# A change to a kernel

A Trainium2 kernel in raw Bass. Each change is traced through the code before it is run; then its result is given, and at the end why.

## The inputs

From the reference program:

~~~python
D_MODEL = 1024
BATCH = 1
SEQ = 256
DEPTH = 2
HEAD_DIM = 64
MIX_WIDTH = D_MODEL
DIFF_WIDTH = MIX_WIDTH // 2
MOBA_WIDTH = MIX_WIDTH - DIFF_WIDTH
DIFF_HEADS = DIFF_WIDTH // (2 * HEAD_DIM)
DIFF_V_DIM = 2 * HEAD_DIM
MOBA_HEADS = MOBA_WIDTH // HEAD_DIM
PROJ_WIDTH = 3 * DIFF_WIDTH + 3 * MOBA_WIDTH
N_BIAS_HEADS = DIFF_HEADS + MOBA_HEADS
D_FF = ((8 * D_MODEL // 3 + 127) // 128) * 128
CONV_WIDTH = 3
DIFF_Q_BLOCK = 128
MOBA_BLOCK = 256
MOBA_TOPK = 3
MOBA_Q_CHUNK = 64
REL_BUCKETS = 32
REL_MAX_EXACT = REL_BUCKETS // 2
REL_MAX_DISTANCE = 1024
NORM_EPS = 1e-6
GRID_W = 64
CTX_LEN = 256
MIX_WIDTH_2 = D_MODEL
A_HEADS = MIX_WIDTH_2 // (2 * HEAD_DIM)
A_WIDTH = A_HEADS * HEAD_DIM
DECAY_LORA = 64
ICLR_LORA = 64
GATE_LORA = 128
B_HEADS = MIX_WIDTH_2 // (2 * HEAD_DIM)
B_KV_HEADS = 2
WINDOW = 128
BLOCK = 128
C_HEADS = MIX_WIDTH_2 // (2 * HEAD_DIM)
NA_KH = 8
NA_KW = 16
NA_QC = 16
NA_KC = 32
D_HEADS = MIX_WIDTH_2 // (2 * HEAD_DIM)
D_KV_HEADS = 2
def setup_inputs(seed=0):
    out = dict(first_inputs(seed))
    for name, value in second_inputs(seed + 1).items():
        if name != "x":
            out[name + "_2"] = value
    return out
def setup_inputs(seed=0):
    import zlib
    import numpy as np
    out = dict(_drawn_inputs(seed))
    spreads = {}
    factors = {'ln_attn_g': 3.881,
     'qk_norm_g': 5.699,
     'diff_subln_g': 6.801,
     'ln_ffn_g': 4.736,
     'conv_b': 4.69,
     'g_post_mix_2': 13.652,
     'g_pre_ff_2': 11.17,
     'g_post_ff_2': 16.459,
     'a_w2_2': 22.273,
     'a_a0_2': 6.065,
     'a_gn_w_2': 24.531,
     'a_gn_b_2': 56.944,
     'b_sink_2': 45.798,
     'c_rpb_2': 10.391,
     'd_q_gain_2': 8.0,
     'd_k_gain_2': 8.0,
     'a_k_k_2': 2.757,
     'a_r_k_2': 4.145}
    for name, (base, spread) in spreads.items():
        noise = np.random.default_rng([zlib.crc32(name.encode()), seed]).standard_normal(out[name].shape)
        drawn = base * np.exp(spread * noise) if base else spread * noise
        out[name] = __import__('jax').numpy.asarray(drawn.astype(out[name].dtype))
    for name, factor in factors.items():
        out[name] = (out[name] * factor).astype(out[name].dtype)
    return out
~~~

## The kernel

This version passes the check below. Parts that the changes do not touch are left out, as marked.

~~~python
import math
from contextlib import ExitStack
import numpy as np
import concourse.bass as bass
from concourse import mybir
F32 = mybir.dt.float32
U8 = mybir.dt.uint8
R32 = mybir.dt.float32r
ALU = mybir.AluOpType
ACT = mybir.ActivationFunctionType
AX_X = mybir.AxisListType.X
P = 128
# ... lines 13 to 17 left out
HD = 64
# ... lines 19 to 27 left out
AT = A_IN // P
# ... lines 29 to 38 left out
HIGH = 3
# ... lines 40 to 101 left out
def first_and_second_block(nc, I, consts, out):
    with ExitStack() as ctx:
# ... lines 104 to 124 left out
        arena = sb("arena", [P, n_arena + (HIGH + RAW) * SLOT])
# ... lines 126 to 166 left out
        def col(name, i=0, n=1):
            if name == "conv_w":
                return pcol[:, 4 + i // P, i % P:i % P + n]
            g, r = param_at[name]
            return pcol[:, g, r + i:r + i + n]
        acc_at, tr_at, sc_at = {}, {}, {}
        fills = [0, 0, 0]
        def stage(key, acc=0, tr=0, sc=0):
# ... lines 175 to 178 left out
        acc_full, tr_full, sc_full = sem("acc_full"), sem("tr_full"), sem("sc_full")
# ... lines 180 to 182 left out
        POOLS = {"acc": (banks, acc_full, acc_drained), "tr": (trs, tr_full, tr_drained), "sc": (scs, sc_full, sc_drained)}
        def bank(pool, f):
            return POOLS[pool][0][f % len(POOLS[pool][0])]
        def claim(pe, pool, f):
            b, _, drained = POOLS[pool]
            if f >= len(b):
                pe.wait_ge(drained[f % len(b)], f // len(b))
            return b[f % len(b)]
# ... lines 191 to 202 left out
        chunk_at = {}
# ... lines 204 to 278 left out
        def ahead_act(act, g):
            g = min(g, chunk_at["out2_0"] - 1) if held[0] else g
            while splits["high"] < len(split_chunks) and split_chunks[splits["high"]] <= g:
                n = splits["high"]
                c = split_chunks[n]
                wait_landed(act, c)
                if n >= HIGH:
                    act.wait_ge(*release[split_chunks[n - HIGH]])
                act.activation(r32(high_slot(c)[:, 0:size(c)]), raw_slot(c)[:, 0:size(c)], ACT.Copy).then_inc(high_made, 1)
                splits["high"] += 1
        def ahead_dve(dve, g):
            g = min(g, chunk_at["out2_0"] - 1) if held[1] else g
            while splits["low"] < len(split_chunks) and split_chunks[splits["low"]] <= g:
                n = splits["low"]
                c = split_chunks[n]
                dve.wait_ge(high_made, n + 1)
                w = raw_slot(c)[:, 0:size(c)]
                dve.tensor_tensor(r32(w), w, r32(high_slot(c)[:, 0:size(c)]), ALU.subtract).then_inc(split_made, 1)
                splits["low"] += 1
# ... lines 298 to 432 left out
        dve_chain = sem("dve_chain")
        chain = [0]
        def link(dve, ins):
            chain[0] += 1
            ins.then_inc(dve_chain, 1)
            dve.wait_ge(dve_chain, chain[0])
# ... lines 439 to 522 left out
        def tok_gemm(pe, key, f, kts, blocks, lhsT, ready=None):
            g = chunk_at[key]
            for tts in blocks:
                for k0 in range(0, kts, 4):
# ... lines 527 to 530 left out
                    for n, tt in enumerate(tts):
# ... lines 532 to 535 left out
                        if k0 + kn == kts:
                            ins.then_inc(acc_full, 1)
# ... lines 538 to 552 left out
        def feat_gemm(pe, key, f, n, rhs):
            for i in range(n):
# ... lines 555 to 561 left out
                ins.then_inc(acc_full, 1)
# ... lines 563 to 565 left out
        class Attention:
# ... lines 567 to 595 left out
            def scores(self, pe, u):
                for m, f in enumerate(self.banks_of(u)):
                    ps = claim(pe, "acc", f)
                    pe.matmul(ps[:, 0:self.width(u)], self.q(u, m), self.k(u, m), start=True, stop=True).then_inc(acc_full, 1)
# ... lines 600 to 728 left out
        def param_dmas(eng, groups, landed):
            eng.wait_ge(params_cleared, 2 if groups[-1] else 1)
            for g in groups:
                r = 0
                for name, n in PARAM_GROUPS[g]:
# ... lines 734 to 736 left out
                    if name in HALF_ROWS:
                        eng.dma_start(prow[r:r + n, g, :].rearrange("n (two c) -> n two c", two=2),
                                      flat.rearrange("(n c) -> n c", c=HD).unsqueeze(1).broadcast_to([n, 2, HD])).then_inc(landed, 16)
# ... lines 740 to 767 left out
        def setup_pe(pe):
            pe.wait_ge(ident_landed, 16)
            pe.wait_ge(params_landed, 16 * len(PARAM_GROUPS[0]))
            pe.transpose(claim(pe, "tr", tr_at["params"])[:, 0:P], prow[:, 0, :], ident).then_inc(tr_full, 1)
# ... lines 772 to 779 left out
        def setup_bias_pe(pe):
# ... lines 781 to 783 left out
            pe.matmul(claim(pe, "acc", f)[:, 0:10], ones[0:1, :], lprod[0:1, 0:10], start=True, stop=True).then_inc(acc_full, 1)
            pe.wait_ge(first_landed, 32)
            f = acc_at["t5"]
            pe.matmul(claim(pe, "acc", f)[0:N_BIAS, 0:384], relb[0:REL_BUCKETS, :], first_const("bucket_hot")[0:REL_BUCKETS, :],
                      start=True, stop=True).then_inc(acc_full, 1)
        def t5_pe(pe):
            pe.wait_ge(t5_landed, 16)
            for i in range(N_BIAS // 2):
                ps = claim(pe, "acc", acc_at["t5_rows"] + i)
                pe.matmul(ps[:, :], first_const("flip"), hankel[:, 2 * i:2 * i + 2, :], start=True, stop=True).then_inc(acc_full, 1)
# ... lines 794 to 819 left out
            dve.tensor_scalar(neg_sink[:, :], bcast[:, 2:10], -1.0, None, ALU.mult).then_inc(drain("acc", acc_at["bcast"]), 1)
            f = acc_at["t5"]
            dve.tensor_copy(t5_vec[0:N_BIAS, :], filled(dve, "acc", f)[0:N_BIAS, 0:384]).then_inc(drain("acc", f), 1)
        def t5_dve(dve):
# ... lines 824 to 826 left out
            for i in range(N_BIAS // 2):
                ps = filled(dve, "acc", f + i)
                dve.tensor_tensor(t5_bias[:, 2 * i:2 * i + 2, :], ps[:, :].rearrange("p (a b) -> p a b", a=2),
                                  first_const("causal").unsqueeze(1).broadcast_to([P, 2, SEQ]), ALU.add)\
                   .then_inc(drain("acc", f + i), 1)
        def setup_bias_act(act):
# ... lines 833 to 835 left out
            act.activation(silu_c[:, :, 0], col("c_2", 0, KT), ACT.Silu)
            act.activation(silu_c[:, :, 1], col("c_ctx_2", 0, KT), ACT.Silu).then_inc(silu_ready, 1)
        mod_ready = sem("mod_ready")
        def ada_pe(pe, att, i):
# ... lines 840 to 842 left out
            ps = claim(pe, "sc", att.ada_fill(i))
# ... lines 844 to 854 left out
        def ada_turn(pe, att, i):
            wait_drained(pe, "sc", att.ada_fill(i))
            ps = claim(pe, "tr", att.ada_tr[i])
# ... lines 858 to 860 left out
        def ada_dve(dve, att, i):
            l, c = att.ada[i] // N_ADA, att.ada[i] % N_ADA
            ps = filled(dve, "tr", att.ada_tr[i])
            dve.tensor_tensor(mod[:, l, 4 * c:4 * c + 4, :], ps[:, 0:8].rearrange("p (a b) -> p a b", a=4),
                              col("b_ada_2", 6 * KT * l + 4 * c, 4).unsqueeze(2).broadcast_to([P, 4, 2]), ALU.add)\
               .then_inc(drain("tr", att.ada_tr[i]), 1)
        def ada_gains(dve, att, l):
            wait_drained(dve, "tr", att.ada_tr[att.ada.index(N_ADA * (l + 1) - 1)])
            for w, (pre, post) in enumerate([("g_pre_mix_2", "g_post_mix_2"), ("g_pre_ff_2", "g_post_ff_2")]):
                scale, gate = mod[:, l, (3 * w + 1) * KT:(3 * w + 2) * KT, :], mod[:, l, (3 * w + 2) * KT:(3 * w + 3) * KT, :]
                dve.scalar_tensor_tensor(mod_gain[:, l, w], scale, 1.0, col(pre, KT * l, KT).unsqueeze(2).broadcast_to([P, KT, 2]),
                                         ALU.add, ALU.mult)
                dve.tensor_tensor(mod_gate[:, l, w], gate, col(post, KT * l, KT).unsqueeze(2).broadcast_to([P, KT, 2]),
# ... lines 874 to 878 left out
        def qkv_pe(pe, l):
            norm_wait(pe, ("attn", l))
            g = chunk_at[("qkv", l)]
            for cb in range(6):
                f = acc_at[("qkv", l)] + 2 * cb
                for k0 in (0, 4):
                    w = parts(pe, g)
                    g += 1
                    for tt in range(TT):
                        ps = claim(pe, "acc", f + tt) if k0 == 0 else bank("acc", f + tt)
# ... lines 889 to 891 left out
                        if k0:
                            ins.then_inc(acc_full, 1)
                    if k0 == 0:
                        ins.then_inc(chunk_read, 1)
                if cb in PREV:
                    for tt in range(TT):
# ... lines 898 to 900 left out
                        ps = claim(pe, "tr", t)
# ... lines 902 to 908 left out
        def qkv_act(act, l):
            g = chunk_at[("qkv", l)]
            for cb in range(6):
                ahead_act(act, g + 2 * cb + HIGH)
# ... lines 913 to 922 left out
                ahead_act(act, g + 2 * cb + 1 + HIGH)
                if cb in PREV and QK[PREV[cb]] % 2 == 1:
                    for tt in range(TT):
                        t, ps, dst = qk_turned(act, l, 2 * QK[PREV[cb]] + tt)
                        act.activation(dst, ps, ACT.Identity, scale=col("qk_norm_g", 4 * l + QK[PREV[cb]])).then_inc(drain("tr", t), 1)
# ... lines 928 to 932 left out
        def qkv_dve(dve, l):
            g = chunk_at[("qkv", l)]
            for cb in range(6):
                ahead_dve(dve, g + 2 * cb + HIGH)
                if cb in QK:
                    for tt in range(TT):
# ... lines 939 to 941 left out
                        link(dve, dve.tensor_reduce(qk_ss[:, c:c + 8], sq[:, tt, :].rearrange("p (h e) -> p h e", e=HD), AX_X, ALU.add))
                        dve.tensor_scalar(qk_ms[:, c:c + 8], qk_ss[:, c:c + 8], 1.0 / HD, EPS, ALU.mult, ALU.add).then_inc(qk_mean, 1)
                    for tt in range(TT):
# ... lines 945 to 950 left out
                        dve.tensor_tensor(qn[:, tt, :].rearrange("p (h e) -> p h e", e=HD),
                                          bank("acc", f)[:, :].rearrange("p (h e) -> p h e", e=HD),
                                          qk_rs[:, c:c + 8].unsqueeze(2).broadcast_to([P, 8, HD]), ALU.mult).then_inc(drain("acc", f), 1)
                if cb in PREV and QK[PREV[cb]] % 2 == 0:
                    for tt in range(TT):
                        t, ps, dst = qk_turned(dve, l, 2 * QK[PREV[cb]] + tt)
                        dve.tensor_scalar(dst, ps, col("qk_norm_g", 4 * l + QK[PREV[cb]]), SCALE, ALU.mult, ALU.mult).then_inc(drain("tr", t), 1)
                ahead_dve(dve, g + 2 * cb + 1 + HIGH)
# ... lines 959 to 987 left out
        def subnorm_dve(dve, l, att):
            def hook(u):
# ... lines 990 to 992 left out
                if u == 15:
# ... lines 994 to 997 left out
                    for qt in range(TT):
                        y = y1[:, qt, 0:512].rearrange("p (h e) -> p h e", e=P)
                        dve.tensor_tensor(y, y, rs[:, qt, :].unsqueeze(2).broadcast_to([P, 4, P]), ALU.mult).then_inc(sub_scaled, 1)
# ... lines 1001 to 1004 left out
        def yT1_pe(pe, l, att):
# ... lines 1006 to 1008 left out
            for g in range(4):
                f = tr_at[("yT1", l)] + g
                ps = claim(pe, "tr", f)
# ... lines 1012 to 1037 left out
        def add_dve(dve, key, kts):
# ... lines 1039 to 1043 left out
                    dve.tensor_tensor(x, x, ps[:, :], ALU.add).then_inc(drain("acc", f), 1)
            tok_walk(dve, ahead_dve, key, kts, 2, add, last=False)
        conv_scaled, act_done, g_full, g_high, g_done = (
            sem("conv_scaled"), sem("act_done"), sem("g_full"), sem("g_high"), sem("g_done"))
        def up1_pe(pe, l):
            norm_wait(pe, ("ffn", l))
            for i in range(FT):
                w = parts(pe, chunk_at[("up1", l)] + i)
                f = acc_at[("up1", l)] + i
                ps = claim(pe, "acc", f)
# ... lines 1054 to 1057 left out
                ins.then_inc(acc_full, 1)
        def conv_col(l, j, i, s):
            return col("conv_w", (l * CONV + j) * 2 * FT + s * FT + i)
        def up1_act(act, l):
            for i in range(FT + 2):
                n = FT * l + i
                if i < FT:
# ... lines 1065 to 1067 left out
                    for s in range(2):
                        act.activation(conv[:, i % 2, s, :], ps[:, s * SEQ:(s + 1) * SEQ], ACT.Identity,
                                       bias=col("conv_b", l * 2 * FT + s * FT + i), scale=conv_col(l, 2, i, s)).then_inc(conv_scaled, 1)
# ... lines 1071 to 1076 left out
                if i < FT:
                    ahead_act(act, chunk_at[("up1", l)] + i + HIGH)
        def up1_dve(dve, l):
            for i in range(FT):
# ... lines 1081 to 1083 left out
                for j, back in ((1, 1), (0, 2)):
# ... lines 1085 to 1087 left out
                    if j:
                        link(dve, ins)
                ins.then_inc(drain("acc", f), 1)
                ahead_dve(dve, chunk_at[("up1", l)] + i + HIGH)
# ... lines 1092 to 1109 left out
        pA = r2.take(AT, S2)
# ... lines 1111 to 1123 left out
        rr, kf, vf = pA[:, 0:4, :], pA[:, 4:8, :], pA[:, 8:12, :]
# ... lines 1125 to 1127 left out
        lc, kka, kd = [None] * 2, [None] * 2, [None] * 2
        r3 = Region(at_rwkv, slots=HIGH + RAW)
        lc[0] = r3.take(4, S2)
        kd[0] = r3.take(4, S2)
        lc[1] = r3.take(4, S2)
        kka[1] = r3.take(4, S2)
        kka[0] = yT[0][:, 0:4, :]
        kd[1] = kf
# ... lines 1136 to 1138 left out
        for d, sc_ in enumerate(scans):
# ... lines 1140 to 1148 left out
            sc_.x = r.take(4, P) if d else pA[:, 13, :].rearrange("p (j c) -> p j c", j=4)
# ... lines 1150 to 1160 left out
        r3 = Region(at_made, slots=HIGH + RAW)
        lora = r3.take(2, 512)
        sig = r3.take(2, S2)
        iclr = r3.take(2, S2)
        g2 = pA[:, 12, :]
# ... lines 1166 to 1196 left out
        def projA_act(act):
            act.wait_ge(shift_mid_set, 1)
            for i in range(AT):
                f = acc_at["projA"] + i
                act.activation(pA[:, i, :], filled(act, "acc", f)[:, :], ACT.Identity,
                               scale=shift_mid[:, i:i + 1]).then_inc(shift_scaled, 1)
                if i % 2 == 1 or i == AT - 1:
                    ahead_act(act, chunk_at["projA"] + i // 2 + HIGH)
            for i, func in ((12, ACT.Tanh), (14, ACT.Sigmoid)):
                wait_drained(act, "acc", acc_at["projA"] + i)
                act.activation(pA[:, i, :], pA[:, i, :], func).then_inc(lora_in, 1)
        def projA_dve(dve):
            prev, nxt = col("a_mu_prev_2", 0, AT), col("a_mu_next_2", 0, AT)
            link(dve, dve.tensor_tensor(shift_mid[:, :], prev, nxt, ALU.add))
            dve.tensor_scalar(shift_mid[:, :], shift_mid[:, :], -1.0, 1.0, ALU.mult, ALU.add).then_inc(shift_mid_set, 1)
            for i in range(AT):
# ... lines 1213 to 1215 left out
                p = pA[:, i, :].rearrange("p (s t) -> p s t", s=2)
                link(dve, dve.scalar_tensor_tensor(p[:, :, 1:], ps[:, :, 0:SEQ - 1], col("a_mu_prev_2", i), p[:, :, 1:], ALU.mult, ALU.add))
                dve.scalar_tensor_tensor(p[:, :, 0:SEQ - 1], ps[:, :, 1:], col("a_mu_next_2", i), p[:, :, 0:SEQ - 1],
                                         ALU.mult, ALU.add).then_inc(drain("acc", f), 1)
                if i % 2 == 1 or i == AT - 1:
                    ahead_dve(dve, chunk_at["projA"] + i // 2 + HIGH)
# ... lines 1222 to 1225 left out
        def rope(dve, x, heads, tt, tmp, done, count):
# ... lines 1227 to 1230 left out
            dve.tensor_tensor(t0.rearrange("p (h e) -> p h e", h=heads), x.rearrange("p (h e) -> p h e", h=heads),
                              cos.unsqueeze(1).broadcast_to([P, heads, HD]), ALU.mult)
            for b in range(2):
                ins = dve.tensor_tensor(ts[:, :, :, b, :], xs[:, :, :, 1 - b, :],
                                        ss[:, :, b, :].unsqueeze(1).broadcast_to([P, heads, 2, 16]), ALU.mult)
            link(dve, ins)
            dve.tensor_tensor(x, t0, t1, ALU.add).then_inc(done, 1)
            dve.wait_ge(done, count)
        def projB_pe(pe):
            tok_gemm(pe, "projB", acc_at["projB"], KT, [ALL] * 2, lambda kt, tt: both(uT, lambda v: v[:, kt, tt * P:(tt + 1) * P]))
            for tt in ALL:
# ... lines 1242 to 1245 left out
                for x, n, f in ((q_tok, 4, 2 * tt), (k_tok, 2, 2 * tt + 1)):
                    ps = claim(pe, "tr", tr_at["projB"] + f)
# ... lines 1248 to 1250 left out
        def dup_heads(ps, n=2):
            return ps.rearrange("p (k e) -> p k e", k=2).unsqueeze(2).broadcast_to([P, 2, n, HD])
        def projB_act(act):
# ... lines 1254 to 1262 left out
            tok_walk(act, ahead_act, "projB", KT, 2, qkv)
# ... lines 1264 to 1270 left out
        def projB_dve(dve):
            tok_walk(dve, ahead_dve, "projB", KT, 2)
# ... lines 1273 to 1296 left out
        def yTB_pe(pe, atts):
# ... lines 1298 to 1300 left out
            for tt in ALL:
                f = tr_at["yTB"] + tt
                ps = claim(pe, "tr", f)
# ... lines 1304 to 1318 left out
        kk_squared, kk_rn, kk_wide, kk_done = sem("kk_squared"), sem("kk_rn"), sem("kk_wide"), sem("kk_done")
        bd_cleared = sem("bd_cleared")
        cum_done, decay_ready, prep_done = sem("cum_done"), sem("decay_ready"), sem("prep_done")
        l_mid, l_end, l_step, f_step = ([stats(4 * NCH) for _ in range(2)] for _ in range(4))
        kk_ss, kk_rs = stats(4 * 8), stats(4 * 8)
        by_chunk = lambda v: v.rearrange("p (j c) -> p j c", j=4)
        ORDER = [list(range(NCH)), [3, 2, 1, 0, 7, 6, 5, 4]]
        def kk_dve(dve):
            projA_wait(dve)
            for j in range(4):
# ... lines 1329 to 1336 stand in the diff
                ps = filled(dve, "tr", f)
                if j == 0:
                    dve.wait_ge(kk_done, 4)
                dve.tensor_tensor(kk[:, j, :], kk[:, j, :], ps[:, :], ALU.mult).then_inc(drain("tr", f), 1)
        def kk_act(act):
            for j in range(4):
                act.wait_ge(kk_done, j + 1)
                act.activation(lc[0][:, j, :], kk[:, j, :], ACT.Square).then_inc(kk_squared, 1)
        def kk_pe(pe):
            f = acc_at["kk"]
            ps = claim(pe, "acc", f)
            for j in range(4):
                pe.wait_ge(kk_squared, j + 1)
                for tt in ALL:
# ... lines 1351 to 1358 stand in the diff
                    c = 8 * tt + 2 * j
                    ins = pe.transpose(ps[:, tt * P:(tt + 1) * P], wide[:, c * HD:(c + 2) * HD], ident)
                ins.then_inc(tr_full, 1)
        def kk_pool(pool):
            wait_drained(pool, "acc", acc_at["kk"])
            pool.tensor_tensor(kk_rs[:, :], kk_ss[:, :], half[:, :], ALU.pow).then_inc(kk_rn, 1)
            for q in scans:
                for x in (q.ar_bd[:, :, :, :], q.bh_bd[:, :, :], q.kh_bd[:, :, :], q.y[:, :, :]):
                    pool.memset(x, 0.0).then_inc(bd_cleared, 1)
            pool.wait_ge(bd_cleared, 8)
# ... lines 1369 to 1383 stand in the diff
                if m >= 2:
                    act.wait_ge(prep_done, m - 1)
                    act.wait_ge(kka_done, m - 1)
                for i, (x, b) in enumerate(((sig, "a_w0_2"), (iclr, "a_a0_2"))):
                    f = prep_fill(d, j, i)
                    act.activation(x[:, j % 2, :], filled(act, "acc", f)[:, :], ACT.Sigmoid, bias=col(b, m)).then_inc(drain("acc", f), 1)
# ... lines 1390 to 1393 left out
        def prep_pool(pool):
            for j in (2, 3):
                wait_drained(pool, "tr", tr_at["kk"] + j)
            for m in range(8):
                d, j = divmod(m, 4)
                wait_drained(pool, "acc", prep_fill(d, j, 1))
                pool.tensor_tensor(kka[d][:, j, :], kk[:, j, :], iclr[:, j % 2, :], ALU.mult).then_inc(kka_done, 1)
            for d in range(2):
# ... lines 1402 to 1410 stand in the diff
                x, t = lc[d][:, j, :], sig[:, j % 2, :]
                if d == 0:
                    ins = dve.tensor_tensor_scan(x, edge[:, 0:S2], t, 0.0, ALU.mult, ALU.add)
                else:
                    ins = dve.tensor_tensor_scan(x[:, ::-1], edge[:, 1:S2 + 1][:, ::-1], t[:, ::-1], 0.0, ALU.mult, ALU.add)
                link(dve, ins)
                link(dve, dve.scalar_tensor_tensor(t, iclr[:, j % 2, :], -1.0, kf[:, j, :], ALU.add, ALU.mult))
                dve.scalar_tensor_tensor(kd[d][:, j, :], t, col("a_k_a_2", j), kf[:, j, :], ALU.mult, ALU.add).then_inc(prep_done, 1)
                if j < 3:
                    continue
                chunked = lc[d].rearrange("p j (c t) -> p (j c) t", t=CH)
                link(dve, dve.tensor_copy(l_mid[d], chunked[:, :, CH // 2 - 1 + d]))
                link(dve, dve.tensor_tensor(chunked, chunked, l_mid[d].unsqueeze(2).broadcast_to([P, 4 * NCH, CH]), ALU.subtract))
                link(dve, dve.tensor_copy(l_end[d], chunked[:, :, 0 if d else CH - 1]))
                mid, end, step = by_chunk(l_mid[d]), by_chunk(l_end[d]), by_chunk(l_step[d])
                link(dve, dve.memset(l_step[d], 0.0))
# ... lines 1427 to 1434 stand in the diff
        def cols_of(x, lev, i):
            if len(x.shape) == 3:
                x = x.rearrange("p j c -> p (j c)")
            n = x.shape[1] // HD
            return x.rearrange("p (h b two m) -> p h b two m", h=n, two=2, m=1 << lev)[:, :, :, i, :]
        def in_pairs(x, lev):
            return x.rearrange("p (h b m) -> p h b m", h=8, m=1 << lev)
        def rows_of(lev, i):
            at, n = HD - (HD >> lev), HD >> lev + 1
            return pairs8[:, i, at:at + n].unsqueeze(1).unsqueeze(3).broadcast_to([P, 8, n, 1 << lev])
# ... lines 1445 to 1455 left out
        def step_exps(act, d, s):
# ... lines 1457 to 1463 left out
            act.activation(q.l_pe[:, :, incl:incl + CH], lc[d][:, :, sl], ACT.Exp, scale=-DECAY)
            act.activation(q.l_pe[:, :, CH * d:CH * d + 1], by_chunk(l_mid[d])[:, :, ci:ci + 1], ACT.Exp, scale=DECAY)
            act.activation(q.l_pi[:, :, :], lc[d][:, :, sl], ACT.Exp, scale=DECAY).then_inc(pe_exp[d], 1)
        def step_ar(dve, d, s):
            q, sl, incl = scans[d], chunk_cols(d, s), 1 - d
            dve.wait_ge(pe_exp[d], s + 1)
            if s:
                dve.wait_ge(bd_done[d], 2 * s)
            dve.scalar_tensor_tensor(q.ar[:, :, 0, :], kk[:, :, sl], -1.0, q.l_pe[:, :, 1 - incl:1 - incl + CH], ALU.mult, ALU.mult)
            dve.tensor_tensor(q.ar[:, :, 1, :], rr[:, :, sl], q.l_pe[:, :, incl:incl + CH], ALU.mult).then_inc(ar_done[d], 1)
        def step_bk(pool, d, s):
# ... lines 1475 to 1481 left out
            for hd, h in enumerate(HEADS):
                for i, (x, y) in enumerate(((q.bh_bd, kka[d]), (q.kh_bd, kd[d]))):
                    pool.tensor_tensor(x[h, :, h], y[h, :, sl], q.l_pi[h, :, :], ALU.mult).then_inc(bk_done[d], 1)
                    pool.wait_ge(bk_done[d], 4 * s + 2 * hd + i + 1)
        def step_identity(pool, d, s):
            q, one = scans[d], ident.unsqueeze(1).broadcast_to([P, 4, P])
            if s:
                pool.wait_ge(acc_full, chain_fill(s - 1, d, "y") + 1)
# ... lines 1490 to 1498 left out
        def step_pe(pe, s):
# ... lines 1500 to 1505 left out
            def turn(d, i):
                x = (vf[:, :, chunk_cols(d, s)], scans[d].bh_bd, scans[d].kh_bd)[i]
                ps = claim(pe, "tr", turned_fill(s, d, i))
# ... lines 1509 to 1511 left out
            for d, q in enumerate(scans):
                pe.wait_ge(bk_done[d], 4 * s + 4)
                pe.wait_ge(ar_done[d], s + 1)
                for g in range(2):
                    ps = claim(pe, "acc", nq_fill(s, d, g))
# ... lines 1517 to 1520 left out
                    ins.then_inc(acc_full, 1)
            for lev in range(LEVELS):
                if lev:
                    for d, q in enumerate(scans):
                        ps = claim(pe, "sc", lev_fill(s, d, lev, 0))
                        blocks(ps, 0, lambda j: q.nq[:, j, 0, :], lambda j: cols_of(q.x[:, j, :], lev, d)).then_inc(sc_full, 1)
                turn(*TURNS[lev])
                for d, q in enumerate(scans):
                    if lev == 0:
                        pe.wait_ge(n_set[d], 2 * s + 2)
                    ps = claim(pe, "sc", lev_fill(s, d, lev))
# ... lines 1532 to 1540 left out
            for d, q in enumerate(scans):
# ... lines 1542 to 1547 left out
                ps = claim(pe, "acc", chain_fill(s, d, "g"))
# ... lines 1549 to 1552 left out
                ins.then_inc(acc_full, 1)
            for d, q in enumerate(scans):
                wait_drained(pe, "sc", lev_fill(s, d, LEVELS - 1))
                wait_drained(pe, "acc", chain_fill(s, d, "g"))
                ps = claim(pe, "acc", chain_fill(s, d, "u"))
                blocks(ps, 0, lambda j: q.xt[:, j, :], lambda j: q.g[:, j, :]).then_inc(acc_full, 1)
            for d, q in enumerate(scans):
# ... lines 1560 to 1562 left out
                ps = claim(pe, "acc", chain_fill(s, d, "s"))
# ... lines 1564 to 1566 left out
                ins.then_inc(acc_full, 1)
            for d, q in enumerate(scans):
                ps = claim(pe, "acc", chain_fill(s, d, "y"))
# ... lines 1570 to 1574 left out
                ins.then_inc(acc_full, 1)
        def step_act(act, s):
# ... lines 1577 to 1585 left out
            for d, q in enumerate(scans):
                act.wait_ge(ar_done[d], s + 1)
                if s:
                    act.wait_ge(acc_full, chain_fill(s - 1, d, "y") + 1)
# ... lines 1590 to 1609 left out
        def step_dve(dve, s):
            def matrices(d, g):
                q, f = scans[d], nq_fill(s, d, g)
                tri = const(f"tri{d}").rearrange("p (a h t) -> p a h t", a=3, h=2)
                for i in range(2):
                    x = bank("acc", f)[:, i * 2 * P + CH:(i + 1) * 2 * P].rearrange("p (a t) -> p a t", a=3).unsqueeze(2).broadcast_to([P, 3, 2, CH])
                    ins = dve.tensor_tensor(q.nq[:, 2 * g + i, 1:4, :].rearrange("p a (h t) -> p a h t", h=2), x, tri, ALU.mult)
                ins.then_inc(drain("acc", f), 1)
            for d, q in enumerate(scans):
                for g in range(2):
                    ps = filled(dve, "acc", nq_fill(s, d, g))
                    n_t = ps[:, :].rearrange("p (i a t) -> p i a t", i=2, a=4)[:, :, 0, :].unsqueeze(2).broadcast_to([P, 2, 2, CH])
                    strict = const(f"tri{d}")[:, P:2 * P].rearrange("p (h t) -> p h t", h=2).unsqueeze(1).broadcast_to([P, 2, 2, CH])
# ... lines 1623 to 1625 left out
            for lev in range(LEVELS):
# ... lines 1627 to 1640 left out
                if lev == 4 and s + 1 < NCH:
                    for d in range(2):
                        step_ar(dve, d, s + 1)
            for d, q in enumerate(scans):
# ... lines 1645 to 1648 left out
                else:
                    wait_drained(dve, "acc", chain_fill(s - 1, d, "s"))
                    link(dve, dve.tensor_tensor(q.s_tmp[:, :, :], x, q.state[:, s % 2], ALU.add))
                    x = q.s_tmp[:, :, :]
                dve.tensor_tensor(q.state[:, (s + 1) % 2], x, by_chunk(f_step[d])[:, :, ci:ci + 1].broadcast_to([P, 4, CH]), ALU.mult)\
# ... lines 1654 to 1665 left out
        gn_var_ready, gn_rstd, y_normed, bonus_in = sem("gn_var_ready"), sem("gn_rstd"), sem("y_normed"), sem("bonus_in")
# ... lines 1667 to 1672 left out
            for what in "sy":
                for d in range(2):
                    wait_drained(eng, "acc", chain_fill(NCH - 1, d, what))
        def rwkv_out_dve(dve):
            for d in range(2):
# ... lines 1678 to 1695 stand in the diff
                    wait_drained(dve, "tr", tr_at["rwkv_out"] + 2 * j + i)
                a = y_full[:, j, :]
                dve.tensor_tensor(lc[0][:, j, :], filled(dve, "acc", f)[:, :], vf[:, j, :], ALU.mult).then_inc(drain("acc", f), 1)
                link(dve, dve.tensor_scalar(a, a, col("a_gn_w_2", j), col("a_gn_b_2", j), ALU.mult, ALU.add))
                wait_drained(dve, "acc", f)
                link(dve, dve.tensor_tensor(a, a, lc[0][:, j, :], ALU.add))
                dve.tensor_tensor(a, a, filled(dve, "acc", f + 1)[:, :], ALU.mult).then_inc(drain("acc", f + 1), 1)
# ... lines 1703 to 1705 left out
        def rwkv_out_pe(pe):
# ... lines 1707 to 1709 left out
            for j in range(4):
                for i in range(2):
                    f = tr_at["rwkv_out"] + 2 * j + i
                    ps = claim(pe, "tr", f)
# ... lines 1714 to 1716 left out
            for j in range(4):
                f = acc_at["rwkv_out"] + 2 * j
                pe.wait_ge(bonus_in, j + 1)
                pe.matmul(claim(pe, "acc", f)[:, :], head_ones, kd[0][:, j, :], start=True, stop=True).then_inc(acc_full, 1)
                pe.matmul(claim(pe, "acc", f + 1)[:, :], g2[:, j * P:(j + 1) * P], pA[:, 14, :], start=True, stop=True).then_inc(acc_full, 1)
# ... lines 1722 to 1738 left out
        class Post:
# ... lines 1740 to 1761 left out
            def tensor_gate(self, pe):
                for i in range(len(self.streams)):
                    pe.wait_ge(gate_diag, self.gates_before + i + 1)
                    for hf in range(2):
                        ps = claim(pe, "acc", self.gate0 + 2 * i + hf)
                        pe.matmul(ps[:, :], ones, self.diag[:, i, 4 * hf:4 * hf + 4, :].rearrange("p a b -> p (a b)"),
                                  start=True, stop=True).then_inc(acc_full, 1)
# ... lines 1769 to 1773 left out
            def scalar(self, act):
# ... lines 1775 to 1780 left out
                tok_walk(act, ahead_act, self.product, self.kts, 2, squares)
            def vector(self, dve):
# ... lines 1783 to 1789 left out
                        dve.tensor_tensor(self.o[:, t, cols], bank("acc", f)[:, :], self.gate_of(t)[:, cols], ALU.mult).then_inc(drain("acc", f), 1)
                tok_walk(dve, ahead_dve, self.product, self.kts, 2, keep_product, last=False)
                for f in range(self.f0 + 2 * n - 4, self.f0 + 2 * n):
                    wait_drained(dve, "acc", f)
                link(dve, dve.tensor_tensor(self.sum[:, :], self.ss[:, 0:n], self.ss[:, n:2 * n], ALU.add))
                self.mean(dve)
                self.update(dve)
            def add_round(self, dve, key, first):
# ... lines 1798 to 1806 left out
                tok_walk(dve, ahead_dve, key, ET, 2, add, last=key != ("ff2", EIGHTHS - 1))
# ... lines 1808 to 1837 left out
        def hidden_act(act, key, n0, n, place):
            for i in range(n + 1):
# ... lines 1840 to 1848 left out
                if i < n and i % 2:
                    ahead_act(act, chunk_at[key] + i // 2 + HIGH)
        def hidden_dve(dve, key, n0, n, place):
            for i in range(n + 1):
# ... lines 1853 to 1860 left out
                if i < n and i % 2:
                    ahead_dve(dve, chunk_at[key] + i // 2 + HIGH)
# ... lines 1863 to 1876 left out
        def ff0_scalar(act, post):
            for e in range(EIGHTHS + 1):
# ... lines 1879 to 1883 left out
                else:
                    tok_walk(act, ahead_act, ("ff2", e - 1), ET, 2)
# ... lines 1886 to 1944 left out
        def near_pe(pe):
            pe.wait_ge(near_landed, 16 * 32)
            for i in range(8):
                ps = claim(pe, "acc", acc_at["near"] + i)
                pe.matmul(ps[:, :], flip64, hankels[i // 4][:, 2 * (i % 4):2 * (i % 4) + 2, :].rearrange("p a b -> p (a b)"),
                          start=True, stop=True).then_inc(acc_full, 1)
        def near_used(eng):
            eng.wait_ge(acc_full, acc_at["near"] + 4)
        def near_dve(dve):
            for i in range(8):
                f = acc_at["near"] + i
                win = const("near")[:, (i // 4) * SEQ:(i // 4 + 1) * SEQ].unsqueeze(1).broadcast_to([P, 2, SEQ])
# ... lines 1957 to 1963 left out
        def proj1_pe(pe):
# ... lines 1965 to 1969 left out
            for n, (x, f, nh, c, lat) in enumerate(D_UNITS):
                pe.wait_ge(d_normed, n + 1)
                ps = claim(pe, "tr", tr_at["proj1"] + n)
# ... lines 1973 to 1975 left out
        def proj1_act(act):
            for i in range(4):
                act.activation(cqT[:, i, :], filled(act, "acc", PQ + i)[:, 0:SEQ], ACT.Copy, scale=SCALE).then_inc(drain("acc", PQ + i), 1)
                if i % 2:
                    ahead_act(act, chunk_at["proj1"] + i // 2 + HIGH)
            for i in range(4):
                act.activation(ckT[:, i, :], filled(act, "acc", PK + i)[:, :], ACT.Copy).then_inc(drain("acc", PK + i), 1)
                if i % 2:
                    ahead_act(act, chunk_at["proj1_k"] + i // 2 + HIGH)
# ... lines 1985 to 1987 left out
            def d_units(units):
                for n in units:
# ... lines 1990 to 2001 left out
            tok_walk(act, ahead_act, "proj1_tok", KT, 3, lambda b: c_values() if b == 0 else d_units(range(2) if b == 1 else range(2, 6)))
# ... lines 2003 to 2015 left out
        def proj1_dve(dve):
            dve.wait_ge(gains_landed, 32)
            for key in ("proj1", "proj1_k"):
                for i in range(2):
                    wait_drained(dve, "acc", (PQ if key == "proj1" else PK) + 2 * i + 1)
                    ahead_dve(dve, chunk_at[key] + i + HIGH)
            def means(units):
                for n in units:
                    mean(n, *D_UNITS[n])
            def mean(n, x, f, nh, c, lat):
                wait_drained(dve, "acc", f)
                link(dve, dve.tensor_reduce(d_ss[:, c:c + nh], sq2[:, n % 2, 0:nh * HD].rearrange("p (h e) -> p h e", e=HD), AX_X, ALU.add))
                dve.tensor_scalar(d_ms[:, c:c + nh], d_ss[:, c:c + nh], 1.0 / HD, EPS, ALU.mult, ALU.add).then_inc(d_mean, 1)
            tok_walk(dve, ahead_dve, "proj1_tok", KT, 3, lambda b: means(range(2) if b == 1 else range(2, 6)) if b else None)
            for n, (x, f, nh, c, lat) in enumerate(D_UNITS):
                dve.wait_ge(d_rstd, n + 1)
                xh = x.rearrange("p (h e) -> p h e", e=HD)
                link(dve, dve.tensor_tensor(xh, xh, d_rs[:, c:c + nh].unsqueeze(2).broadcast_to([P, nh, HD]), ALU.mult))
                ins = dve.tensor_tensor(xh, xh, gain_row[:, 0 if n < 2 else 1, :].unsqueeze(1).broadcast_to([P, nh, HD]), ALU.mult)
                if lat is not None:
                    link(dve, ins)
# ... lines 2037 to 2051 left out
        def yT2_pe(pe, atts):
# ... lines 2053 to 2055 left out
            for g in range(4):
                f = tr_at["yT1_2"] + g
                ps = claim(pe, "tr", f)
# ... lines 2059 to 2078 left out
        mix0 = Post("mix0", 0, 0, (1, 0), o_mix0, gate_mix0, diag_mix0, None, scan_over, "out2_0", KT)
# ... lines 2080 to 2114 left out
        def first_norm(l, which):
            gain = lambda kt: col("ln_attn_g" if which == "attn" else "ln_ffn_g", KT * l + kt)
            return (which, l), h_lat, stream_ready(l, which), gain, None, hT
        @block.sync
        def _(sp):
            first_sync_dma(sp)
            for g in range(len(chunks)):
# ... lines 2122 to 2126 left out
                if g == chunk_at["out2_0"]:
# ... lines 2128 to 2166 left out
        def _(act):
            norm_act(act, *first_norm(0, "attn"))
            ahead_act(act, 0)
            setup_bias_act(act)
            norm_high(act, *first_norm(0, "attn"))
            ahead_act(act, HIGH - 1)
            for l in range(DEPTH):
# ... lines 2174 to 2177 left out
                ahead_act(act, chunk_at[("out1", l)] + HIGH - 1)
                yT1_act(act, l)
                tok_walk(act, ahead_act, ("out1", l), KT, 2)
                norm_scalar(act, first_norm(l, "ffn"))
                up1_act(act, l)
                tok_walk(act, ahead_act, ("down1", l), FT, 2)
# ... lines 2184 to 2189 left out
            act.dma_start(lora[:, 0, :], I["a_w2_2"][0].rearrange("d l c -> (d l) c")).then_inc(lora_landed, 16)
            act.dma_start(lora[:, 1, :], I["a_a2_2"][0].rearrange("d l c -> (d l) c")).then_inc(lora_landed, 16)
            kk_act(act)
            prep_act(act)
            for s in range(NCH):
                step_act(act, s)
# ... lines 2196 to 2203 stand in the diff
            norm_scalar(act, *mod_norms(1, 0))
            proj1_act(act)
            mix1.scalar_gate(act)
            att_c.scalar(act)
            att_d.scalar(act)
# ... lines 2209 to 2215 left out
        def _(pe):
# ... lines 2217 to 2233 left out
            projA_pe(pe)
            projB_pe(pe)
            projB_wait(pe)
            att_bl.tensor(pe)
# ... lines 2238 to 2244 stand in the diff
            rwkv_out_pe(pe)
            pe.wait_ge(yA_low, 4)
            for tt in (2, 3):
                wait_drained(pe, "tr", tr_at["yTB"] + tt)
            tok_gemm(pe, "out2_0", mix0.f0, KT, [ALL] * 2, mix_lhs(yT))
# ... lines 2250 to 2271 left out
        def _(dve):
            lambda_dve(dve)
            setup_dve(dve)
            for l in range(DEPTH):
                norm_dve(dve, *first_norm(l, "attn"))
                if l == 0:
                    ahead_dve(dve, 0)
                    setup_bias_dve(dve)
                ahead_dve(dve, chunk_at[("qkv", l)] + HIGH - 1)
# ... lines 2281 to 2287 left out
                ahead_dve(dve, chunk_at[("out1", l)] + HIGH - 1)
# ... lines 2289 to 2291 left out
                ahead_dve(dve, chunk_at[("up1", l)] + HIGH - 1)
# ... lines 2293 to 2297 left out
            ahead_dve(dve, chunk_at["projA"] + HIGH - 1)
            projA_dve(dve)
            projB_dve(dve)
            att_bl.vector(dve)
            att_bc.vector(dve)
# ... lines 2303 to 2315 stand in the diff
            ahead_dve(dve, chunk_at[("ff1", 0)] + HIGH - 1)
            ff0_vector(dve, ff0)
            near_dve(dve)
            near_used(dve)
            for norm in mod_norms(1, 0):
                norm_dve(dve, *norm)
            ahead_dve(dve, chunk_at["proj1"] + HIGH - 1)
# ... lines 2323 to 2329 left out
            ahead_dve(dve, chunk_at["ff1_1"] + HIGH - 1)
            hidden_dve(dve, *ff1_tiles)
            ff1.vector(dve)
_INS = ["x", "ln_attn_g", "w_in", "qk_norm_g", "diff_lambda", "diff_subln_g", "w_out", "ln_ffn_g", "w_up", "conv_w",
        "conv_b", "w_down", "rel_bias", "c_2", "ctx_2", "c_ctx_2", "w_ada_2", "b_ada_2", "g_pre_mix_2", "g_post_mix_2",
        "g_pre_ff_2", "g_post_ff_2", "w_in_even_2", "w_in_odd_2", "w_out_2", "w_ff1_2", "w_ff2_2", "a_mu_prev_2",
        "a_mu_next_2", "a_w0_2", "a_w2_2", "a_a0_2", "a_a2_2", "a_g2_2", "a_k_k_2", "a_k_a_2", "a_r_k_2", "a_gn_w_2",
# ... lines 2337 to 2354 left out
~~~

## The check

Each version is built for the chip and then run in the instruction-level simulator with its race detector on. The run must end, and the outputs must be finite and agree with the reference within bounds. A version can fail by a data race, a semaphore race, a deadlock, NaN or inf, wrong values, a read of memory that it has not written, or a refusal by the build. The simulator fills memory that was never written with NaN and refuses most reads of bytes that still belong to an earlier tile.

## Change 1, to the kernel above

~~~diff
--- before.py
+++ after.py
@@ -1329,8 +1329,9 @@
                 dve.tensor_scalar(kk[:, j, :], kf[:, j, :], col("a_k_k_2", j), None, ALU.mult).then_inc(kk_done, 1)
             f = acc_at["kk"]
             dve.tensor_scalar(kk_ss[:, :], filled(dve, "acc", f)[:, 0:32], 1e-24, None, ALU.max).then_inc(drain("acc", f), 1)
+            prep_dve(dve, range(1))
             dve.wait_ge(kk_rn, 1)
-            dve.tensor_copy(lc[0][:, :, :].rearrange("p a (b e) -> p (a b) e", e=HD), kk_rs[:, :].unsqueeze(2).broadcast_to([P, 32, HD]))\
+            dve.tensor_copy(kd[0][:, :, :].rearrange("p a (b e) -> p (a b) e", e=HD), kk_rs[:, :].unsqueeze(2).broadcast_to([P, 32, HD]))\
                .then_inc(kk_wide, 1)
             for j in range(4):
                 f = tr_at["kk"] + j
@@ -1351,8 +1352,9 @@
                     c = 8 * tt + 2 * j
                     ins = pe.matmul(ps[:, c:c + 2], lc[0][:, j, tt * P:(tt + 1) * P], head_ones[:, 0:P:HD], start=True, stop=True)
             ins.then_inc(acc_full, 1)
+            prep_pe(pe, range(2))
             pe.wait_ge(kk_wide, 1)
-            wide = lc[0][:, :, :].rearrange("p a b -> p (a b)")
+            wide = kd[0][:, :, :].rearrange("p a b -> p (a b)")
             for j in range(4):
                 ps = claim(pe, "tr", tr_at["kk"] + j)
                 for tt in ALL:
@@ -1369,15 +1371,15 @@
         kka_done = sem("kka_done")
         def prep_fill(d, j, i):
             return acc_at["prep"] + 8 * d + 2 * j + i
-        def prep_pe(pe):
+        def prep_pe(pe, units):
             pe.wait_ge(lora_landed, 32)
             pe.wait_ge(lora_in, 1)
-            for d in range(2):
+            for m in units:
+                d, j = divmod(m, 4)
                 s = slice(d * 64, d * 64 + 64)
-                for j in range(4):
-                    for i, x in enumerate((pA[s, 12, :], pA[s, 13, :])):
-                        ps = claim(pe, "acc", prep_fill(d, j, i))
-                        pe.matmul(ps[:, :], lora[s, i, j * P:(j + 1) * P], x, start=True, stop=True).then_inc(acc_full, 1)
+                for i, x in enumerate((pA[s, 12, :], pA[s, 13, :])):
+                    ps = claim(pe, "acc", prep_fill(d, j, i))
+                    pe.matmul(ps[:, :], lora[s, i, j * P:(j + 1) * P], x, start=True, stop=True).then_inc(acc_full, 1)
         def prep_act(act):
             for m in range(8):
                 d, j = divmod(m, 4)
@@ -1402,9 +1404,9 @@
                 step_bk(pool, d, 0)
             for d in range(2):
                 step_identity(pool, d, 0)
-        def prep_dve(dve):
+        def prep_dve(dve, units):
             edge = const("scan_edge")
-            for m in range(8):
+            for m in units:
                 d, j = divmod(m, 4)
                 for i in range(2):
                     wait_drained(dve, "acc", prep_fill(d, j, i))
@@ -1427,8 +1429,6 @@
                 for a, b, n in ([(0, 1, 7)] if d == 0 else [(1, 0, 3), (0, 7, 1), (5, 4, 3)]):
                     ins = dve.tensor_tensor(step[:, :, a:a + n], end[:, :, a:a + n], mid[:, :, b:b + n], ALU.add)
                 ins.then_inc(cum_done, 1)
-            for d in range(2):
-                step_ar(dve, d, 0)
         pe_exp, ar_done, bk_done, bd_done, n_set, x_set, xt_set = (
             [sem(f"{name}{d}") for d in range(2)] for name in ("pe_exp", "ar_done", "bk_done", "bd_done", "n_set", "x_set", "xt_set"))
         HEADS = [slice(0, HD), slice(HD, P)]
@@ -1678,18 +1678,19 @@
                 wait_drained(dve, "acc", chain_fill(NCH - 1, d, "y"))
             wide = lambda v: v.unsqueeze(2).broadcast_to([P, 4 * NCH, CH])
             squares = lc[0].rearrange("p j (c v) -> p (j c) v", v=CH)
-            for j in range(4):
-                x = kd[0][:, j, :]
-                link(dve, dve.tensor_tensor(x, x, kd[1][:, j, :], ALU.add))
-                dve.scalar_tensor_tensor(x, rr[:, j, :], col("a_r_k_2", j), x, ALU.mult, ALU.mult).then_inc(bonus_in, 1)
             link(dve, dve.tensor_reduce(gn_sum[:, :], y_all, AX_X, ALU.add))
             link(dve, dve.tensor_scalar(gn_mean[:, :], gn_sum[:, :], 1.0 / HD, None, ALU.mult))
             link(dve, dve.tensor_tensor(y_all, y_all, wide(gn_mean[:, :]), ALU.subtract))
             link(dve, dve.tensor_tensor(squares, y_all, y_all, ALU.mult))
             link(dve, dve.tensor_reduce(gn_sq[:, :], squares, AX_X, ALU.add))
             dve.tensor_scalar(gn_var[:, :], gn_sq[:, :], 1.0 / HD, GN_EPS, ALU.mult, ALU.add).then_inc(gn_var_ready, 1)
+            for j in range(4):
+                x = kd[0][:, j, :]
+                link(dve, dve.tensor_tensor(x, x, kd[1][:, j, :], ALU.add))
+                dve.scalar_tensor_tensor(x, rr[:, j, :], col("a_r_k_2", j), x, ALU.mult, ALU.mult).then_inc(bonus_in, 1)
             dve.wait_ge(gn_rstd, 1)
             dve.tensor_tensor(y_all, y_all, wide(gn_rs[:, :]), ALU.mult).then_inc(y_normed, 1)
+            ahead_dve(dve, chunk_at["out2_0"] + HIGH - 1)
             for j in range(4):
                 f = acc_at["rwkv_out"] + 2 * j
                 for i in range(2):
@@ -2196,8 +2197,8 @@
             scan_over(act)
             held[0] = False
             mix0.scalar_gate(act)
+            ahead_act(act, chunk_at["out2_0"] + HIGH - 1)
             rwkv_out_act(act)
-            ahead_act(act, chunk_at["out2_0"] + HIGH - 1)
             mix0.scalar(act)
             norm_scalar(act, *mod_norms(0, 1))
             ff0_scalar(act, ff0)
@@ -2238,7 +2239,7 @@
             att_bc.tensor(pe)
             yTB_pe(pe, (att_bl, att_bc))
             kk_pe(pe)
-            prep_pe(pe)
+            prep_pe(pe, range(2, 8))
             for s in range(NCH):
                 step_pe(pe, s)
             mix0.tensor_gate(pe)
@@ -2303,13 +2304,14 @@
             ada_gains(dve, att_bc, 1)
             yTB_dve(dve)
             kk_dve(dve)
-            prep_dve(dve)
+            prep_dve(dve, range(1, 8))
+            for d in range(2):
+                step_ar(dve, d, 0)
             for s in range(NCH):
                 step_dve(dve, s)
             scan_over(dve)
             held[1] = False
             rwkv_out_dve(dve)
-            ahead_dve(dve, chunk_at["out2_0"] + HIGH - 1)
             mix0.vector(dve)
             for norm in mod_norms(0, 1):
                 norm_dve(dve, *norm)
~~~

### Trace

1. The hunks in order.
 a. `kk_dve`: `prep_dve(dve, range(1))` now runs before the wait on `kk_rn`. The broadcast of `kk_rs` goes to `kd[0]` instead of `lc[0]`.
 b. `kk_pe`: `prep_pe(pe, range(2))` runs before the wait on `kk_wide`. `wide` is read from `kd[0]`.
 c. `prep_pe` takes units and loops over m (acc fills, `lora`, `pA[:, 12..13]`).
 d. `prep_dve` takes units and loses its closing `step_ar` calls.
 e. `rwkv_out_dve`: the bonus block moves after `gn_var`. An `ahead_dve` call moves in after `y_normed`.
 f. ACT: `ahead_act(out2_0 + HIGH - 1)` moves ahead of `rwkv_out_act`.
 g. PE calls `prep_pe(range(2, 8))`. DVE calls `prep_dve(range(1, 8))`, then `step_ar` for d = 0, 1, and loses the later `ahead_dve`.

2. Can the new PE order stall? `prep_fill(d, j, i) = acc_at["prep"] + 8d + 2j + i`, so m = 0, 1 use offsets 0 to 3 and m = 7 uses 14, 15. The old order was d, j, i, which `divmod(m, 4)` reproduces. The only calls moved past are four `tr` transposes, which increment `tr_full`, so acc increments still come in fill order. A claim may wait for the `kk` fill, which DVE drains in the `kk_ss` line before it enters `prep_dve`. PE then feeds ACT's sigmoids, and `prep_act` follows `kk_act` directly. DVE's wait for fills 0 and 1 can be met without `kk_wide`. For m = 2 ACT needs `prep_done` 1 and `kka_done` 1. The first is given in unit 0; the second needs Pool, which waits for the `tr` drains of `kk`, which need only fills already served. No cycle shows on the printed lines.

3. Is `lc[0]` safe for unit 0? ACT's squares in `lc[0][:, j, :]` are read by the `kk` matmuls, and the last of these increments `acc_full`. DVE's `filled(dve, "acc", f)` for `kk` comes before `prep_dve`, so the scan into `lc[0][:, 0, :]` starts after those reads. The old wide copy would have overwritten that scan result, and `kd[0]` as its destination avoids that. This suspicion closes.

4. Does `kd[0]` hold anything when the wide copy lands? Unit 0 has d = 0, j = 0 and ends with `dve.scalar_tensor_tensor(kd[d][:, j, :], t, col("a_k_a_2", j), kf[:, j, :], ...).then_inc(prep_done, 1)`, a write of `kd[0][:, 0, :]`. The next DVE lines are `dve.wait_ge(kk_rn, 1)` and `dve.tensor_copy(kd[0][:, :, :]...)`. The copy covers 32 groups of 64 = 2048 columns, that is j = 0 to 3 of width 512. So j = 0 is written twice, with the wanted value first.

5. Does anything rewrite it? The second call covers m = 1 to 7: for d = 0 it writes `kd[0][:, 1..3, :]`, and for d = 1 it writes `kd[1]`, which is `kf`. Slice j = 0 keeps the broadcast of `kk_rs`. It is then read by `step_bk` (`y[h, :, sl]` with y = `kd[0]`, every j) and by the bonus block, `x = kd[0][:, j, :]` at j = 0. The loss is therefore certain on every schedule.

6. Are the two writes ordered? The `prep_done` increment is the completion signal of the first write, and DVE never waits on it there. `link` precedes that instruction but does not wrap it. `kk_rn` comes from Pool's `pow`, which waits only for the drain of the `kk` acc fill, before unit 0 began. Its count may already be 1, so the copy can issue directly behind the scalar_tensor_tensor. The Trainium skill's VectorE page warns that the drain between DVE instructions is no data-visibility fence and that a same-engine dependency wants a semaphore. It measures read-after-write, and does not settle write-after-write. The kernel itself waits in that case: `link(dve, dve.memset(l_step[d], 0.0))` precedes adds that only write `step`. `rope` also waits on `done` after its final add, though there the next call overwrites `t0` and `t1`, which that add only read. So the pair in step 4 is a write-after-write with no completion wait between, of the kind the kernel guards elsewhere.

7. Do the `wide` readers have order? PE waits on `kk_wide`, then transposes from `kd[0]`. DVE waits for each `tr` fill j = 0 to 3 before `prep_dve(range(1, 8))` rewrites `kd[0][:, 1, :]`. That closes the PE read against the later writes.

8. Moved `step_ar`: it runs after `prep_dve(1..8)`, as before, and waits on `pe_exp[d]` ≥ 1. The order of its increments of `ar_done` is unchanged.

9. `rwkv_out_dve`: squares go to `lc[0]`, the bonus uses `kd[0]`, `kd[1]` and `rr`, and these are separate from `y_all` on the printed lines. `bonus_in` still reaches 4 before PE's matmuls need it. DVE waits for `gn_rstd` only after issuing the bonus, and ACT or Pool obtain `gn_var_ready` earlier than before. No stall shows.

10. Moved `ahead_act` and `ahead_dve`: both follow `held[...] = False` and `scan_over`. The slots they write share an arena with the regions `Region(at_rwkv, slots=HIGH + RAW)`; whether these overlap live `lc[0]` or `kd[0]` rests on `Region` and the sync-engine lines, which are left out. `ahead_act` itself waits for landing and release. Nothing more can be claimed.

11. Weighing. The certain fault is the overwrite of `kd[0][:, 0, :]` by the wide copy. It is visible in two ways: two DVE writes of the same bytes with no completion wait between, met at the copy; and wrong `kd` in the scan and bonus, seen only when outputs are compared. The race is met first if the detector counts same-engine write pairs, as the `l_step` link suggests; otherwise finite wrong values remain. The forecast is a data race, with wrong values as the close second.

Verdict before the run: it fails with a data race (chance of passing: 3 in 100).

### Result

The version failed with a data race.

~~~text
RaceCondition: Single-core race (core 0)
WRITE(arena) without proper synchronization with prior op WRITE(arena) which is DVE instruction #898, but this WRITE is only synchronized with DVE instructions through #897.
Prior Instruction I-18192 : DVE TensorScalarPtr wait:S[dve_chain]>=191 out=[dt.float32@arena_set+23040:[[42760, 128], [1, 512]]] in=[dt.float32@arena_set+40708:[[42760, 128], [1, 512]], dt.float32@pcol_set+178:[[896, 128], [1, 1]], dt.float32@arena_set+15360:[[42760, 128], [1, 512]]] op0=AluOpType.mult reverse0=False op1=AluOpType.add reverse1=False apply_transpose=False is_tensor_scalar_addr=False is_scalar_tensor_tensor=True is_tensor_tensor_scan=False negate_second_output=False  update:S[prep_done]++1
Current Instruction I-18194 : DVE TensorCopy wait:S[kk_rn]>=1 out=[dt.float32@arena_set+23040:[[42760, 128], [1, 2048]]] in=[dt.float32@stat_set+425:[[1460, 128], [1, 32], [0, 64]]]  update:S[kk_wide]++1
~~~

## Trying a fix

Steps 4 to 6 found this fault. I-18192 is unit 0's `scalar_tensor_tensor` into `kd[0][:, 0, :]` at 23040. I-18194 is the `kk_rs` broadcast over 2048 columns from 23040. The broadcast needs another home, because a wait alone would leave the value lost.

~~~diff
--- before.py
+++ after.py
@@ -1332,5 +1332,5 @@
             prep_dve(dve, range(1))
             dve.wait_ge(kk_rn, 1)
-            dve.tensor_copy(kd[0][:, :, :].rearrange("p a (b e) -> p (a b) e", e=HD), kk_rs[:, :].unsqueeze(2).broadcast_to([P, 32, HD]))\
+            dve.tensor_copy(lc[1][:, :, :].rearrange("p a (b e) -> p (a b) e", e=HD), kk_rs[:, :].unsqueeze(2).broadcast_to([P, 32, HD]))\
                .then_inc(kk_wide, 1)
             for j in range(4):
@@ -1355,5 +1355,5 @@
             prep_pe(pe, range(2))
             pe.wait_ge(kk_wide, 1)
-            wide = kd[0][:, :, :].rearrange("p a b -> p (a b)")
+            wide = lc[1][:, :, :].rearrange("p a b -> p (a b)")
             for j in range(4):
                 ps = claim(pe, "tr", tr_at["kk"] + j)
~~~

`lc[1]` is first written by `prep_dve` at m = 4, after DVE has waited for all four `kk` transposes, so the broadcast is read before it is replaced and unit 0's `kd[0]` survives. The new risk is an earlier user of the bytes of `lc[1]`, which likely ended with attention. The moved `ahead_act` and `ahead_dve` could hide a second fault in left-out lines, over slot overlap or a wait. A pass is more likely than not. Chance of passing: 77 in 100.

The patched version passed the check.

The pass confirms that the race is gone and that no fault hidden behind it fails the check; it was not run on a chip. The patch cures the fault, adds no wait and keeps unit 0's overlap; `lc[1]` is merely taken earlier. The "four `kk` transposes" named before the run are four `tr` fills, each filled by four transposes; DVE waits for all four fills, so the order argued from them stands. `kka[1]`, first written by Pool at m = 4 after its waits for the `kk` drains, would likely serve too. The forecast's earlier users of `lc[1]` and slot overlap rested on left-out lines.

## Why change 1 failed

The rule that decides the case is that two DVE writes of the same bytes need a completion wait or an explicit drain between them. It comes from the message.

In the passing kernel the copy went to `lc[0]`, and all of `prep_dve` came after it, behind DVE's waits for the `tr` fills that read `wide`.

A chip would be harmed in either order: in program order the value of unit 0 is lost, and in the reverse order part of `wide` is lost (not run).

The trace in hindsight. Steps 4 and 6 decided it, and the message confirms their pair of writes.

Step 2 is false in "four `tr` transposes". The loop runs over `tt in ALL` inside each j, four tiles of 128 columns, so there are sixteen transposes and four `tr_full` increments. Its conclusion about acc order stands. Step 5 is false in "certain on every schedule": step 6 finds the two writes unordered, and if unit 0's write lands last, `kd[0][:, 0, :]` keeps its value and part of `wide` is lost instead. Step 11 repeats the error where it calls the overwrite by the wide copy certain.

The result settles step 11's doubt: the checker does count same-engine write pairs of DVE. Step 10's doubt about arena slots rested on left-out lines; the patched version keeps those moved calls and passed the check.

The second fault named, the lost slice of step 5, is absent from the patched version, whose copy no longer touches `kd[0]`.

To carry over. When part of a later stage is hoisted above a step that uses a borrowed scratch buffer, list every buffer the hoisted part writes, including its last unlinked write, and check that the scratch is none of them, unless the value written there is no longer needed and a completion wait or an explicit drain orders the two writes.
